# Two-stage hybrid sequence model with scan, attention and feed-forward layers

A Trainium2 kernel in Tile, and a series of changes to it. Each change is traced through the code, then its result is given.

The kernel runs two first-stage layers in `b1` (a state-space scan, cross attention, differential attention and gated branches) and then two second-stage layers in `b2` (latent attention and feed-forward blocks). `Stream` loads weight chunks by DMA and splits each into a float32r high part and low part, so that `mm3` forms a product from three PE matmuls per pair. `unit` accumulates one output block in a PSUM bank and queues its evacuation in `evq`; the next `flush()` runs it, while `tick()` advances the side generators that interleave other work. `Slots` hands out fixed SBUF tiles from a first-in, first-out Python list, and `Norm` takes sixteen of them for a layer norm that is centred early by a small matmul. Order between engines comes from the tracked reads and writes of each tile, in the order in which the code issues them.

## The inputs

The reference program's inputs, by name, type and shape:

~~~text
x: float32 [1, 256, 1024]
mem: float32 [1, 256, 1024]
positions: int32 [1, 256]
w_in: float32 [2, 1024, 14400]
conv_w: float32 [2, 5, 3072]
conv_b: float32 [2, 3072]
dt_bias: float32 [2, 2, 32]
a_log: float32 [2, 2, 32]
d_skip: float32 [2, 32]
ssd_norm_w: float32 [2, 2048]
diff_lam: float32 [2, 4, 64]
diff_norm_w: float32 [2, 128]
w_mem_kv: float32 [2, 1024, 2048]
w_br_ssd: float32 [2, 2048, 1024]
w_br_diff: float32 [2, 1024, 1024]
w_br_cross: float32 [2, 1024, 1024]
gate_b: float32 [2, 3, 1024]
w_out: float32 [2, 1024, 1024]
ln_g: float32 [2, 1024]
ln_b: float32 [2, 1024]
meta_tokens_2: float32 [16, 1024]
ffn1_w_up_2: float32 [2, 1024, 5632]
ffn1_w_down_2: float32 [2, 2816, 1024]
mix_w_in_2: float32 [2, 1024, 4000]
mix_b_gate_2: float32 [2, 2, 1024]
conv_w_2: float32 [2, 3, 512]
q_norm_g_2: float32 [2, 256]
w_uq_2: float32 [2, 256, 768]
kv_norm_g_2: float32 [2, 128]
w_ukv_2: float32 [2, 128, 1024]
w_br_conv_2: float32 [2, 512, 1024]
w_br_mla_2: float32 [2, 512, 1024]
w_o_2: float32 [2, 1024, 1024]
ffn2_w_up_2: float32 [2, 1024, 5632]
ffn2_w_down_2: float32 [2, 2816, 1024]
ln_g_2: float32 [2, 3, 1024]
ln_b_2: float32 [2, 3, 1024]
~~~

## The kernel

This version passes the check below. Parts that the changes do not touch are left out, as marked.

~~~python
import math
from contextlib import ExitStack
import numpy as np
import concourse.bass as bass
import concourse.tile as tile
from concourse import mybir
from concourse._compat import with_exitstack
F32 = mybir.dt.float32
R32 = mybir.dt.float32r
I32 = mybir.dt.int32
AF = mybir.ActivationFunctionType
ALU = mybir.AluOpType
AX = mybir.AxisListType
PSUM = bass.MemoryType.PSUM
DRAM = bass.MemoryType.DRAM
P = 128
WB, SB, AHEAD, NU = 3, 4, 300, 4
POOL = {"B": 2, "C": 2, "xs": 2, "z": 2, "chb": 3}
UPN, MID, NCHB = 4, 5, 4
S1 = 256
NM = 16
S2 = S1 + NM
SX = S2 + 2
KD = 8
DEPTH = 2
ALPHA = (2 * DEPTH) ** 0.25
EPS = 1e-5
RMS_EPS = 1e-6
OZ, OXS, OB, OC, ODT = 0, 2048, 4096, 4608, 5120
ODQ, ODK, ODV, ODG, OCQ, OCG, OGL = 5184, 6208, 7232, 8256, 9280, 10304, 11328
NF = 22
def plan_first(layer):
    out = []
    def cols(key, name, ranges, k0=0, k1=KD):
        out.append((key, [(name, layer, kt, ranges) for kt in range(k0, k1)]))
    def wide(key, name, c0, half):
        for q in range(4):
            cols((key, half, q), name, [(c0 + half * 512, 512)], 2 * q, 2 * q + 2)
# ... lines 39 to 45 left out
    for j in range(16):
        cols(("xs", j), "w_in", [(OXS + j * P, P)])
    for half in range(2):
        wide("mv", "w_mem_kv", 1024, half)
# ... lines 50 to 78 left out
    def cols(key, name, ranges, k0=0, k1=KD):
        out.append((key, [(name, layer, kt, ranges) for kt in range(k0, k1)]))
    def ffn(n):
        for j in range(NF):
            cols(("up%d" % n, 0, j), "ffn%d_w_up_2" % n, [(j * P, P)])
            cols(("up%d" % n, 1, j), "ffn%d_w_up_2" % n, [((NF + j) * P, P)])
        for m in range(KD):
            for q, (a, b) in enumerate(((0, 8), (8, 16), (16, 22))):
                cols(("dn%d" % n, m, q), "ffn%d_w_down_2" % n, [(m * P, P)], a, b)
# ... lines 88 to 117 left out
PLANS = [plan_first(0), plan_first(1), plan_second(0), plan_second(1)]
def chunk_cols(chunk):
    return sum(n for _, _, _, ranges in chunk[1] for _, n in ranges)
def offsets(sizes):
    o, at = {}, 0
    for name, n in sizes:
        o[name] = at
        at += n
    o["_n"] = at
    return o
# ... lines 128 to 130 left out
CST = offsets([("ident", P), ("mL", P), ("mU", P), ("sA", P), ("sB", P), ("o512", P), ("o1024", P),
# ... lines 132 to 137 left out
    def put(name, a):
        dst, o = (c, CST) if name in CST else (c2, CST2)
        dst[:, o[name]:o[name] + a.shape[1]] = a
# ... lines 141 to 165 left out
class Slots:
    def __init__(self, pool, n, width, dtype, tag):
        self.dtype = dtype
        self.free_list = [pool.tile([P, width], dtype, tag=f"{tag}{i}", name=f"{tag}{i}") for i in range(n)]
    def get(self):
        return self.free_list.pop(0)
    def put(self, *ts):
        self.free_list.extend(ts)
class Pair:
    def __init__(self, h, l):
        self.h, self.l = h, l
def on_pool(key):
    if key[0] in ("up1", "up2"):
        return key[2] < UPN and key[1] == 1
    return key[-1] % POOL[key[0]] == 1 if key[0] in POOL else False
class Stream:
# ... lines 182 to 192 left out
    def load(self):
        i = self.loaded
        d, off, n, _ = self.at[i]
        w = self.pool.tile([P, 1024], F32, tag="w", name=f"w{i}", bufs=WB)
        self.nc.sync.dma_start(w[:, :n], self.drams[d][off:off + P * n].rearrange("(p c) -> p c", c=n))
        self.w[i] = w
        self.loaded += 1
    def split(self):
# ... lines 201 to 205 left out
        h = self.pool.tile([P, 1024], R32, tag="wh", name=f"wh{i}", bufs=SB)
        l = self.pool.tile([P, 1024], R32, tag="wl", name=f"wl{i}", bufs=SB)
        self.nc.scalar.activation(h[:, :n], w[:, :n], AF.Copy)
        (self.nc.gpsimd if on_pool(key) else self.nc.vector).tensor_tensor(l[:, :n], w[:, :n], h[:, :n].bitcast(F32), op=ALU.subtract)
        self.hl[i] = Pair(h, l)
        self.done += 1
    def get(self, key):
        i = self.i
        assert self.at[i][3] == key, (self.at[i][3], key)
        n = len(self.at)
        with self.tc.high_priority(offset=AHEAD):
            while self.done < min(i + 2, n):
                self.split()
            while self.loaded < min(i + 4, n):
                self.load()
        self.i += 1
        return self.hl.pop(i)
@with_exitstack
def kernel_body(ctx: ExitStack, tc: tile.TileContext, x_t, mem_t, meta_t, pos, prm1, prm2, cst, cst2,
                           w0, w1, w2, w3, out):
    nc = tc.nc
    V, A, G, T = nc.vector, nc.scalar, nc.gpsimd, nc.tensor
    const = ctx.enter_context(tc.tile_pool(name="const", bufs=1))
    wpool = ctx.enter_context(tc.tile_pool(name="wpool", bufs=4))
    psum = ctx.enter_context(tc.tile_pool(name="psum", bufs=1, space=PSUM))
    dram = ctx.enter_context(tc.tile_pool(name="dram", bufs=2, space=DRAM))
    def bank(tag, bufs):
        return psum.tile([P, 512], F32, tag=tag, name=tag, bufs=bufs)
    def mm():
        return bank("mm", 4)
    def sc():
        return bank("sc", 2)
    def tr():
        return bank("tr", 1)
    def pv():
        return bank("pv", 1)
    cs = const.tile([P, CST["_n"]], F32, name="cs")
    p1 = [const.tile([P, P1["lam"]], F32, name=f"p1_{l}") for l in range(DEPTH)]
    p2 = []
    def C(name, n=P):
        return cs[:, CST[name]:CST[name] + n]
    ident = C("ident")
    def c1(l, name, i=0, n=1):
        return p1[l][:, P1[name] + i:P1[name] + i + n]
    def c2(l, name, i=0, n=1):
        return p2[l][:, P2[name] + i:P2[name] + i + n]
    eps = const.tile([P, 4], F32, name="eps")
# ... lines 253 to 255 left out
    st = Stream(tc, wpool, PLANS, [w0, w1, w2, w3])
    with tc.high_priority(offset=3 * AHEAD):
        st.load()
    XR = Slots(const, 16, SX, R32, "xr")
    XH = [XR.get() for _ in range(KD)]
    XL = [XR.get() for _ in range(KD)]
    XW = Slots(const, 16, SX, R32, "xw").free_list
    def split_to(h, l, src):
        A.activation(h, src, AF.Copy)
        V.tensor_tensor(l, src, h.bitcast(F32), op=ALU.subtract)
    def mm3(ps, items, start=True, stop=True):
        n = len(items)
        for i, (w, x) in enumerate(items):
            T.matmul(ps, w.h, x.h, start=start and i == 0, stop=False)
            T.matmul(ps, w.h, x.l, start=False, stop=False)
            T.matmul(ps, w.l, x.h, start=False, stop=stop and i == n - 1)
    def wsl(w, c, n=P):
        return Pair(w.h[:, c:c + n], w.l[:, c:c + n])
    evq = []
    sides = []
    def flush():
        while evq:
            evq.pop(0)()
    def tick():
        for s in list(sides):
            for _ in range(s[1]):
                try:
                    next(s[0])
                except StopIteration:
                    sides.remove(s)
                    break
    def finish():
        while sides:
            tick()
    def until(cond):
        while not cond():
            assert sides
            tick()
    def unit(keys, xs, width, evac, mid=None):
        ps = mm()
        nk = len(xs)
        k = 0
        for key in keys:
            w = st.get(key)
            n = min(8, nk - k)
            items = [(wsl(w, i * P), xs[k + i]) for i in range(n)]
            if mid is not None:
                mm3(ps[:, :width], items[:MID], stop=False)
                mid()
                items = items[MID:]
            mm3(ps[:, :width], items, start=k == 0 and mid is None, stop=k + n == nk)
            k += n
        flush()
        evq.append(lambda: evac(ps))
        tick()
    def wide(key, half, xs, evac):
        ps = [mm(), mm()]
        for q in range(4):
# ... lines 314 to 324 left out
    class Norm:
        def __init__(self, slots, width, mul, eps_col, gb, X, c0=0, off=0):
            self.slots, self.width, self.mul, self.eps_col, self.gb = slots, width, mul, eps_col, gb
            self.off, self.to = off, slice(off, off + width)
            self.X, self.sl = X, slice(c0, c0 + width)
            self.own = [slots.get() for _ in range(KD + 8)]
            self.d = [t[:, :width] for t in self.own[:KD]]
            self.acc, self.sqa, self.dsum, self.cen, *self.sq = (t[:, :width] for t in self.own[KD:])
            self.cps = None
            for m in range(KD):
                G.tensor_tensor(self.d[m], X[m].h[:, self.sl].bitcast(F32), X[m].l[:, self.sl].bitcast(F32),
                                op=ALU.add)
        def centred(self, m):
            d, last = self.d, m == KD - 1
            s = self.sq[m % 4]
            E = V if last else G
            A.activation(s, d[m], AF.Square)
            if m == 0:
                self.first = s
            else:
                E.tensor_tensor(self.dsum, d[0] if m == 1 else self.dsum, d[m], op=ALU.add)
                E.tensor_tensor(self.sqa, self.first if m == 1 else self.sqa, s, op=ALU.add)
            if self.raw is not None:
                r = self.raw[m]
                g = self.gb(m)[:, 0:1]
                A.activation(r.h[:, self.to], d[m], AF.Copy, scale=g)
                V.scalar_tensor_tensor(r.l[:, self.to], d[m], g, r.h[:, self.to].bitcast(F32),
                                       op0=ALU.mult, op1=ALU.subtract)
            if m == KD - 2:
                A.activation(eps[:, 3:4], s[:, 0:1], AF.Sqrt)
        def evac(self, m, ps):
            d, p, cen = self.d, ps[:, :self.width], self.cen
            def shift(m):
                V.scalar_tensor_tensor(d[m], d[m], self.mul, cen, op0=ALU.mult, op1=ALU.subtract)
            if m < 2:
                V.scalar_tensor_tensor(d[m], d[m], self.mul, p, op0=ALU.mult, op1=ALU.add)
                if m == 1:
                    V.tensor_tensor(self.acc, d[0], d[1], op=ALU.add)
                return
            if m == 2:
                V.tensor_copy(cen, self.cps[:, :self.width])
                shift(2)
            V.tensor_tensor(d[m], d[m], p, op=ALU.add)
            if m == 2:
                for j in range(2):
                    V.tensor_tensor(d[j], d[j], cen, op=ALU.subtract)
                    self.centred(j)
            self.centred(m)
            if m < KD - 1:
                shift(m + 1)
        def run(self, keys_of, acts, raw):
            self.raw = raw
            w = self.width
            if raw is not None:
                c = slice(self.off + w, self.off + w + 2)
                for m in range(KD):
                    split_to(raw[m].h[:, c], raw[m].l[:, c], self.gb(m))
            for m in range(KD):
                unit(keys_of(m), acts, w, lambda ps, m=m: self.evac(m, ps))
                if m == 2:
                    self.cps = sc()
                    T.matmul(self.cps[:, :w], C("o256"), self.acc, start=True, stop=True)
            flush()
        def stats(self):
            w = self.width
            s1, s2 = sc(), sc()
            T.matmul(s1[:, :w], C("o1024"), self.dsum, start=True, stop=True)
            T.matmul(s2[:, :w], C("o1024"), self.sqa, start=True, stop=True)
            self.mean, self.rstd = self.acc, self.cen
            A.activation(self.dsum, s1[:, :w], AF.Square)
            V.tensor_copy(self.mean, s1[:, :w])
            V.tensor_tensor(self.rstd, s2[:, :w], self.dsum, op=ALU.subtract)
            A.activation(self.sqa, self.rstd, AF.Sqrt, bias=eps[:, self.eps_col:self.eps_col + 1])
            V.reciprocal(self.rstd, self.sqa)
        def fold(self, ps, c):
            n = self.off + self.width
            e = self.slots.get()
            V.scalar_tensor_tensor(e[:, self.to], self.mean, ps[:, n:n + 1], ps[:, self.to], op0=ALU.mult,
                                   op1=ALU.subtract, reverse1=True)
            V.tensor_copy(c, ps[:, n + 1:n + 2])
            if self.off:
                V.tensor_scalar(e[:, :self.off], ps[:, :self.off], c, None, op0=ALU.subtract)
            return e
        def normal(self, m, done, on_vector=False):
            d, gb = self.d[m], self.gb(m)
            (G if m >= 4 else V).tensor_tensor(d, d, self.mean, op=ALU.subtract)
            V.tensor_tensor(d, d, self.rstd, op=ALU.mult)
            if on_vector:
                V.tensor_scalar(d, d, gb[:, 0:1], gb[:, 1:2], op0=ALU.mult, op1=ALU.add)
            else:
                A.activation(d, d, AF.Identity, bias=gb[:, 1:2], scale=gb[:, 0:1])
            done(m, d)
        def close(self):
            self.slots.put(*self.own)
    with ExitStack() as b1:
        FP = b1.enter_context(tc.tile_pool(name="b1f", bufs=1))
        RS = Slots(FP, 16, S1, R32, "b1r")
        RS.put(*(t[:, :S1] for t in XW))
        FS = Slots(FP, 42, S1, F32, "b1s")
        tv = b1.enter_context(tc.tile_pool(name="b1v", bufs=1))
        cosT = FP.tile([P, S1], F32, name="cosT")
        sinT = FP.tile([P, S1], F32, name="sinT")
        nlam = FP.tile([P, DEPTH], F32, name="nlam")
        dnw = FP.tile([P, DEPTH], F32, name="dnw")
        tl = slice(NM, S2)
        def rope_tables(pool):
            ang, kk, rr = FS.get(), FS.get(), FS.get()
            pi = pool.tile([P, S1], I32, name="pi")
# ... lines 433 to 437 left out
            PH = float(np.float32(math.pi / 2))
            PL = math.pi / 2 - PH
            LIM = 3.1415925
# ... lines 441 to 449 left out
                V.tensor_scalar(rr, rr, LIM, -LIM, op0=ALU.min, op1=ALU.max)
                A.activation(dst, rr, AF.Sin)
            V.tensor_scalar(sinT, sinT, C("sgn", 1), None, op0=ALU.mult)
            FS.put(ang, kk, rr)
        def lambdas(l):
            li = 0.8 - 0.6 * math.exp(-0.3 * l)
            lq, lt, ls = FS.get(), FS.get(), FS.get()
            nc.sync.dma_start(lq, prm1[l][:, P1["lam"]:])
            for i in range(2):
                a, b = (lq[:, c:c + 64] for c in (128 * i, 128 * i + 64))
                V.tensor_tensor(lt[:, 64 * i:64 * i + 64], a, b, op=ALU.mult)
                V.reduce_sum(ls[:, i:i + 1], lt[:, 64 * i:64 * i + 64], axis=AX.X)
            A.activation(ls[:, 0:2], ls[:, 0:2], AF.Exp)
            V.tensor_tensor(nlam[:, l:l + 1], ls[:, 1:2], ls[:, 0:1], op=ALU.subtract)
            V.tensor_scalar(nlam[:, l:l + 1], nlam[:, l:l + 1], -li, None, op0=ALU.add)
            V.tensor_scalar(dnw[:, l:l + 1], c1(l, "dnw"), 1.0 - li, None, op0=ALU.mult)
            FS.put(lq, lt, ls)
        X1 = [Pair(XH[m][:, tl], XL[m][:, tl]) for m in range(KD)]
        norm = None
        for l in range(DEPTH):
            y = [None] * 16
            BT, CT = [None] * 4, [None] * 4
            mk = []
            silu = [None]
            with ExitStack() as pa:
                ap = pa.enter_context(tc.tile_pool(name=f"pa{l}", bufs=1))
                dttok = ap.tile([P, 2, P], F32, name="dttok")
                nfc = ap.tile([P, 2, 64], F32, name="nfc")
                boff = ap.tile([P, 64], F32, name="boff")
                scr = dram.tile([64, S1], F32, tag="scr", name="scr")
                cbs, xtok = {}, {}
                ready = {"dt": False, "y": 0}
                def ev_dt(ps):
                    u, e, w_, t_ = (FS.get() for _ in range(4))
                    sg = ap.tile([P, 1], F32, name="sg")
                    A.activation(u, ps[:, :S1], AF.Identity, bias=c1(l, "dtb"))
                    A.activation(e, u, AF.Abs)
                    A.activation(e, e, AF.Exp, scale=-1.0)
                    lambdas(l)
                    V.memset(sg, 1.0)
                    A.activation(sg[64:128], c1(l, "alog")[64:128], AF.Exp)
                    V.tensor_scalar(sg[64:128], sg[64:128], -1.0, None, op0=ALU.mult)
                    V.tensor_scalar(w_, e, 1.0, None, op0=ALU.add)
                    V.tensor_scalar(t_, w_, -1.0, None, op0=ALU.add)
                    V.tensor_tensor(e, e, t_, op=ALU.subtract)
                    V.reciprocal(t_, w_)
                    V.tensor_tensor(e, e, t_, op=ALU.mult)
# ... lines 497 to 502 left out
                def dt_gen():
# ... lines 504 to 520 left out
                    rows = ap.tile([64, S1], F32, name="rows")
# ... lines 522 to 543 left out
                def cb_gen():
                    for g in range(4):
# ... lines 546 to 548 left out
                        L = ap.tile([P, 2, P], F32, tag="cbL", name="cbL", bufs=2)
                        U = ap.tile([P, 2, P], F32, tag="cbU", name="cbU", bufs=2)
                        O = ap.tile([P, 2, P], F32, tag="cbO", name="cbO", bufs=2)
# ... lines 552 to 561 left out
                def xt_gen():
                    for g in range(4):
                        while ready["y"] < 4 * g - 4:
                            yield
                        xt = ap.tile([P, 2, 512], F32, tag="xt", name="xt", bufs=2)
# ... lines 567 to 576 left out
                def ssd_gen():
                    fbs = {}
                    last_silu = silu[0].ins
                    def fetch(j):
                        if j < 16:
                            f = ap.tile([P, 2, 2, S1], F32, tag="fb", name="fb", bufs=2)
                            nc.sync.dma_start(f, scr.rearrange("(d h) q -> d h q", d=2)[:, 2 * j:2 * j + 2, :]
                                              .partition_broadcast(P))
                            fbs[j] = f
# ... lines 586 to 597 left out
                    for j in range(16):
# ... lines 599 to 601 left out
                        L, U, O = cbs[g]
                        fb = fbs.pop(j)
                        gs = []
                        for i in range(2):
                            h = 2 * j + i
                            ar = ap.tile([P, 2, P], F32, tag="ar", name="ar", bufs=2)
                            eo = ap.tile([P, 2, P], F32, tag="eo", name="eo", bufs=2)
                            W = ap.tile([P, 2, P], F32, tag="W", name="W", bufs=2)
                            gt = ap.tile([P, 2, S1], F32, tag="gt", name="gt", bufs=4)
# ... lines 611 to 632 left out
                            if i == 0:
                                yield
                        fetch(j + 2)
                        if j:
                            products(j - 1)
                        Gs[j] = gs
                        yield
                    products(15)
                def ev_bc(ps, which, j):
                    t = FS.get()
                    ev_conv(ps, 16 + 4 * (which == "C") + j, t)
                    (BT if which == "B" else CT)[j] = t
                def ev_xs(ps, j):
                    t = FS.get()
                    ev_conv(ps, j, t)
                    y[j] = t
                mr = [Pair(RS.get(), RS.get()) for _ in range(KD)]
                mi = tv.tile([P, KD, S1], F32, tag="dv", name="mi")
                for a, b in ((0, 2), (2, 4), (4, 8)):
                    with tc.high_priority(offset=3 * AHEAD if l == 0 else 0):
                        nc.sync.dma_start(mi[:, a:b, :], mem_t[:, a:b, :])
                        for m in range(a, b):
                            split_to(mr[m].h, mr[m].l, mi[:, m, :])
                        if st.done == 0:
                            st.split()
                if l == 0:
                    xi = tv.tile([P, KD, S1], F32, tag="mv", name="xi")
                    nc.sync.dma_start(cs, cst)
                    nc.sync.dma_start(p1[0], prm1[0][:, :P1["lam"]])
                    for a, b in ((0, 4), (4, 8)):
                        nc.sync.dma_start(xi[:, a:b, :], x_t[:, a:b, :])
                    mt = ap.tile([P, KD, NM], F32, name="mt")
                    for m in range(KD):
                        split_to(X1[m].h, X1[m].l, xi[:, m, :])
                    rope_tables(ap)
                def ev_mk(ps):
                    t = FS.get()
                    with tc.high_priority(offset=AHEAD):
                        A.activation(t, ps[:, :S1], AF.Copy)
                    mk.append(t)
                for m in range(KD):
                    unit([("mk", m)], mr, S1, ev_mk)
                if l == 0:
                    nc.sync.dma_start(mt, meta_t)
                    nc.sync.dma_start(p1[1], prm1[1][:, :P1["lam"]])
                if norm is not None:
                    flush()
                    norm.close()
                    norm = None
                unit([("dt",)], X1, S1, ev_dt)
                sides.append((dt_gen(), 1))
# ... lines 684 to 687 left out
                for j in range(16):
                    unit([("xs", j)], X1, S1, lambda ps, j=j: ev_xs(ps, j))
                flush()
                if l == 0:
# ... lines 692 to 697 left out
                mv = tv.tile([P, KD, S1], F32, tag="mv", name="mv").rearrange("p (a b) c -> p a (b c)", a=2)
                def ev_mv(ps, half):
                    for t in range(2):
                        A.activation(mv[:, t, half * 512:half * 512 + 512], ps[t], AF.Copy)
                for half in range(2):
                    wide("mv", half, mr, lambda ps, half=half: ev_mv(ps, half))
# ... lines 704 to 707 left out
                def ev_cq(ps):
                    t = FS.get()
                    A.activation(t, ps[:, :S1], AF.Copy)
                    cq.append(t)
                for m in range(KD):
                    unit([("cq", m)], X1, S1, ev_cq)
                v = tv.tile([P, KD, S1], F32, tag="dv", name="v").rearrange("p (a b) c -> p a (b c)", a=2)
                def ev_dv(ps, half):
                    for t in range(2):
                        A.activation(v[:, t, half * 512:half * 512 + 512], ps[t], AF.Copy)
                for half in range(2):
                    wide("dv", half, X1, lambda ps, half=half: ev_dv(ps, half))
                flush()
                finish()
            with ExitStack() as pb:
                bp = pb.enter_context(tc.tile_pool(name=f"pb{l}", bufs=1))
                FX = Slots(bp, 10, S1, F32, f"b1x{l}_")
                extra = {id(t) for t in FX.free_list}
                FS.free_list = FS.free_list + FX.free_list
                oc = [None] * KD
                exps = [None]
                def softmax(ps, n, scale, tag):
                    v_ = ps[:, :n * S1].rearrange("p (a b) -> p a b", b=S1)
                    mx = bp.tile([P, 2], F32, tag="mx", name="mx", bufs=2)
                    ss = bp.tile([P, 2], F32, tag="ss", name="ss", bufs=2)
                    pm = bp.tile([P, n, S1], F32, tag=tag, name=tag, bufs=2)
                    V.reduce_max(mx[:, :n], v_, axis=AX.X)
                    V.tensor_scalar(mx[:, :n], mx[:, :n], -scale, None, op0=ALU.mult)
                    for c in range(n):
                        exps[0] = A.activation(pm[:, c, :], v_[:, c, :], AF.Exp, bias=mx[:, c:c + 1], scale=scale,
                                               accum_out=ss[:, c:c + 1])
                    V.reciprocal(ss[:, :n], ss[:, :n])
                    return pm, ss
                def turned(wt, wc, qt):
                    t = tr()
                    for kt in range(2):
                        T.transpose(t[:, kt * P:kt * P + P], wc[:, kt * P:kt * P + P], ident)
                    A.activation(wt[:, :, qt * P:qt * P + P], t[:, :S1].rearrange("p (a b) -> p a b", b=P), AF.Copy)
                def cross_gen():
                    turn, out_of = None, []
# ... lines 748 to 757 left out
                    for n in range(10):
                        h, qt = n // 2, n % 2
                        wc = None
                        if n < 8:
# ... lines 762 to 766 left out
                            wc = bp.tile([P, S1], F32, tag="wcc", name="wcc", bufs=2)
# ... lines 768 to 770 left out
                        if turn is not None:
                            g, q_, w_ = turn
                            if q_ == 0:
                                wts[g] = bp.tile([P, 2, S1], F32, tag="wtc", name="wtc", bufs=2)
                            turned(wts[g], w_, q_)
                            if q_ == 1:
                                FS.put(cq[2 * g], cq[2 * g + 1], mk[2 * g], mk[2 * g + 1])
                        turn = (h, qt, wc) if n < 8 else None
                        yield
                    weights(3)
                qs, ks, kl = [None] * KD, [None] * KD, [None] * KD
                HALF = (slice(0, 64), slice(64, 128))
                def ev_rope(ps, h, is_k):
                    t, sw = FS.get(), FS.get()
                    A.activation(t, ps[:, :S1], AF.Copy)
                    for i in range(4):
                        a, b = 32 * i, 32 * (i ^ 1)
                        nc.sync.dma_start(sw[a:a + 32, :], t[b:b + 32, :])
                    V.tensor_tensor(t, t, cosT, op=ALU.mult)
                    G.tensor_tensor(sw, sw, sinT, op=ALU.mult)
                    V.tensor_tensor(t, t, sw, op=ALU.add)
                    name = "ks" if is_k else "qs"
                    o = bp.tile([P, 2, S1], R32, tag=name, name=name, bufs=2)
                    low = bp.tile([P, 2, S1], R32, tag="kl", name="kl", bufs=2) if is_k else o
                    for c in range(2):
                        a, b = HALF[c], HALF[1 - c]
                        high = o[a, c, :]
                        A.activation(high, t[a, :], AF.Copy)
                        V.tensor_tensor(low[a if is_k else b, c, :], t[a, :], high.bitcast(F32), op=ALU.subtract)
                        if is_k:
                            A.activation(o[b, c, :], t[a, :], AF.Copy)
                            G.tensor_tensor(low[b, c, :], t[a, :], high.bitcast(F32), op=ALU.subtract)
                    if is_k:
                        ks[h], kl[h] = o, low
                    else:
                        qs[h] = o
                    FS.put(t, sw)
                od, vd = [None] * KD, [None] * KD
                def diff_gen():
                    turn, heads, squares = None, [], []
                    while ks[0] is None:
                        yield
                    for _ in range(2):
                        yield
                    for n in range(2 * KD + 3):
                        h, qt = n // 2, n % 2
                        while h < KD and ks[h] is None:
                            yield
                        nxt = None
                        if h < KD:
                            ps = sc()
                            q_ = slice(qt * P, qt * P + P)
                            for c in range(2):
                                o = ps[:, c * S1:c * S1 + S1]
                                T.matmul(o, qs[h][:, c, q_], ks[h][:, c, :], start=True, stop=False)
                                T.matmul(o, qs[h][:, c, q_], kl[h][:, c, :], start=False, stop=True)
                            pm, ss = softmax(ps, 2, 0.125, "pm")
                            V.tensor_tensor(ss[:, 1:2], ss[:, 1:2], nlam[:, l:l + 1], op=ALU.mult)
                            wc = bp.tile([P, S1], F32, tag="wc", name="wc", bufs=2)
                            V.tensor_scalar(wc, pm[:, 0, :], ss[:, 0:1], None, op0=ALU.mult)
                            V.scalar_tensor_tensor(wc, pm[:, 1, :], ss[:, 1:2], wc, op0=ALU.mult, op1=ALU.add)
                            nxt = (h, qt, wc)
                        if squares:
                            g, q = squares.pop(0)
                            ps = pv()
                            T.matmul(ps[:, :S1], C("o128"), q, start=True, stop=True)
                            V.tensor_copy(q, ps[:, :S1])
                            vd[g] = q
                        if heads:
                            g, wt = heads.pop(0)
                            ps = pv()
                            for kt in range(2):
                                T.matmul(ps[:, :S1], v[:, kt, g * P:g * P + P], wt[:, kt, :], start=kt == 0, stop=kt == 1)
                            od[g], q = FS.get(), FS.get()
                            V.tensor_copy(od[g], ps[:, :S1])
                            A.activation(q, ps[:, :S1], AF.Square)
                            squares.append((g, q))
                        if turn is not None:
                            g, q_, w_ = turn
                            if q_ == 0:
                                cur = bp.tile([P, 2, S1], F32, tag="wt", name="wt", bufs=2)
                            turned(cur, w_, q_)
                            if q_ == 1:
                                heads.append((g, cur))
                        turn = nxt
                        yield
                    assert not (turn or heads or squares)
                def diff_norm():
                    for h in range(KD):
                        V.reciprocal(vd[h], vd[h])
                        V.tensor_tensor(od[h], od[h], vd[h], op=ALU.mult)
                        FS.put(vd[h])
                        yield
                gate2 = [None] * KD
                def ev_graw(ps, m):
                    gate2[m] = FS.get()
                    A.activation(gate2[m], ps[:, :S1], AF.Identity, bias=c1(l, "gb", 2 * KD + m))
# ... lines 868 to 877 left out
                ysq = bp.tile([P, S1], F32, name="ysq")
                rst = bp.tile([P, S1], F32, name="rst")
                first = [None]
                def ev_silu(ps):
                    s = FS.get()
                    with tc.issue_after(last_act[0]):
                        silu[0] = A.activation(s, ps[:, :S1], AF.Silu)
                    return s
# ... lines 886 to 905 left out
                def ev_cg(ps, m):
                    s = ev_silu(ps)
                    V.tensor_tensor(s, s, oc[m], op=ALU.mult)
                    yc[m] = Pair(RS.get(), RS.get())
                    split_to(yc[m].h, yc[m].l, s)
                    FS.put(oc[m], s)
                def ev_dg(ps, m):
                    s = ev_silu(ps)
                    V.scalar_tensor_tensor(s, od[m], dnw[:, l:l + 1], s, op0=ALU.mult, op1=ALU.mult)
                    yd[m] = Pair(RS.get(), RS.get())
                    split_to(yd[m].h, yd[m].l, s)
                    FS.put(od[m], s)
# ... lines 918 to 928 left out
                def ev_gate(ps, i, m):
                    gate[0] = FS.get()
                    A.activation(gate[0], ps[:, :S1], AF.Sigmoid, bias=c1(l, "gb", i * KD + m))
                def ev_brc(ps, m):
                    acc[m] = gate2[m]
                    with tc.issue_after(silu[0].ins):
                        A.activation(acc[m], acc[m], AF.Sigmoid)
                    V.tensor_tensor(acc[m], acc[m], ps[:, :S1], op=ALU.mult)
# ... lines 937 to 941 left out
                def ev_brd(ps, m):
                    s = gate[0]
                    V.tensor_tensor(s, s, ps[:, :S1], op=ALU.mult)
                    G.tensor_tensor(acc[m], acc[m], s, op=ALU.add)
                    FS.put(s)
# ... lines 947 to 958 left out
                def ev_gate0(ps, m):
                    ev_gate(ps, 0, m)
                    V.tensor_tensor(gate[0], gate[0], rst, op=ALU.mult)
                def ev_brs(ps, m):
                    s = gate[0]
                    V.tensor_tensor(s, s, ps[:, :S1], op=ALU.mult)
                    V.tensor_tensor(acc[m], acc[m], s, op=ALU.add)
                    FS.put(s)
# ... lines 967 to 990 left out
    with ExitStack() as b2:
        FP = b2.enter_context(tc.tile_pool(name="b2f", bufs=1))
        RS = Slots(FP, 2 * NF - 16, SX, R32, "b2r")
        tp = b2.enter_context(tc.tile_pool(name="b2t", bufs=2))
        FS = Slots(FP, 44, S2, F32, "b2s")
        cs2 = FP.tile([P, CST2["_n"]], F32, name="cs2")
        G.dma_start(cs2, cst2)
        for l in range(DEPTH):
            t = FP.tile([P, P2["_n"]], F32, name=f"p2_{l}")
            G.dma_start(t, prm2[l])
            p2.append(t)
        def C2(name):
            return cs2[:, CST2[name]:CST2[name] + S2]
        kT = FP.tile([P, 8, S2], F32, name="kT")
        cols = FP.tile([P, 8], F32, name="cols")
        vtok = FP.tile([P, 3, 512], F32, name="vtok")
        ub = FP.tile([P, 2 + S2], F32, name="ub")
        V.memset(ub[:, 0:2], 0.0)
        X2 = [Pair(XH[m], XL[m]) for m in range(KD)]
        def body(pairs, width=S2, c0=0):
            return [Pair(p_.h[:, c0:c0 + width], p_.l[:, c0:c0 + width]) for p_ in pairs]
        def step(keys_of, acts, width, mul, eps_col, gb, users, c0=0, off=0):
            nonlocal X2
            old = X2
            n = Norm(FS, width, mul, eps_col, gb, old, c0, off)
            n.run(keys_of, body(acts, width), old if users else None)
            for p_ in acts:
                RS.put(p_.h, p_.l)
            if not users:
                n.stats()
                def final(m, d):
                    nc.sync.dma_start(out[:, m, :], d)
                for m in range(KD):
                    n.normal(m, final, m % 2 == 1)
                return
            X2 = [Pair(RS.get(), RS.get()) for _ in range(KD)]
            raw = body(old, off + width + 2)
            todo = []
            def early(ps, i, ev):
                e, c = n.fold(ps, cols[:, i:i + 1]), cols[:, i:i + 1]
                def rest():
                    G.tensor_tensor(e[:, n.to], e[:, n.to], n.rstd, op=ALU.mult)
                    ev(e, c)
                todo.append(rest)
            for i, (key, ev) in enumerate(users):
                unit([key], raw, off + width + 2, lambda ps, i=i, ev=ev: early(ps, i, ev), n.stats if i == 0 else None)
            flush()
            for m in range(KD):
                n.normal(m, lambda m, d: split_to(X2[m].h[:, n.to], X2[m].l[:, n.to], d))
                if off:
                    A.activation(X2[m].h[:, :off], old[m].h[:, :off].bitcast(F32), AF.Copy)
                    A.activation(X2[m].l[:, :off], old[m].l[:, :off].bitcast(F32), AF.Copy)
            for f_ in todo:
                f_()
# ... lines 1045 to 1047 left out
        class Ffn:
            def __init__(self, n, width=S2):
                self.u, self.d, self.w = "up%d" % n, "dn%d" % n, width
                self.h = [None] * NF
            def gate(self, src, j, bias=0.0):
                self.s = FS.get()
                A.activation(self.s[:, :self.w], src, AF.Silu, bias=bias)
# ... lines 1055 to 1065 left out
                def gate(j):
                    def ev(e, c):
                        self.gate(e[:, :self.w], j, c)
                        FS.put(e)
                    return ((self.u, 0, j), ev)
                def up(j):
                    def ev(e, c):
                        self.up(e[:, :self.w], j, c)
                        FS.put(e)
                    return ((self.u, 1, j), ev)
# ... lines 1076 to 1083 left out
            def down(self, l, ln_i, users):
                step(lambda m: [(self.d, m, q) for q in range(3)], self.h, self.w, 2 * ALPHA, 1,
                     lambda m: c2(l, "lngb", 16 * ln_i + 2 * m, 2), users)
        class Mixer:
            def __init__(self, l):
                self.l, self.c0 = l, NM if l == DEPTH - 1 else 0
                self.lat, self.yv = {}, []
                self.units = [(j, i) for j in range(4) for i in range(3)]
            def latent(self, name, src, bias):
                t, q = FS.get(), FS.get()
                A.activation(t, src, AF.Identity, bias=bias)
                A.activation(q, src, AF.Square, bias=bias)
                self.lat[name] = (t, q)
            def users(self):
                def lat(key, name):
                    def ev(e, c):
                        self.latent(name, e[:, :S2], c)
                        FS.put(e)
                    return (key, ev)
                def kr(e, c):
# ... lines 1104 to 1110 left out
                    FS.put(e, t, u)
                def chb(j, i):
                    def ev(e, c):
                        self.chb(j, i, e[:, self.c0 if i == 2 else 0:S2], c)
                        FS.put(e)
                    return (("chb", j, i), ev)
                return [lat(("ckv",), "kv"), lat(("cq2", 0), "q0"), lat(("cq2", 1), "q1"), (("kr",), kr)] + [
                    chb(j, i) for j, i in self.units[:NCHB]]
            def chb(self, j, i, src, bias=0.0):
                if i == 0:
                    self.hold = FS.get()
# ... lines 1122 to 1130 left out
            def conv(self, j, src, bias=0.0):
                V.scalar_tensor_tensor(ub[:, 2:], src, bias, self.hold, op0=ALU.add, op1=ALU.mult)
                o, w = self.hold, lambda k: c2(self.l, "cw", 3 * j + k)
                A.activation(o, ub[:, 2:], AF.Copy, scale=w(2))
                for k in (1, 0):
                    V.scalar_tensor_tensor(o, ub[:, k:k + S2], w(k), o, op0=ALU.mult, op1=ALU.add)
# ... lines 1137 to 1154 left out
            def run(self, users):
                l, lat = self.l, self.lat
                c0, W = self.c0, S2 - self.c0
                X, XQ = body(X2), body(X2, W, c0)
# ... lines 1159 to 1190 left out
                pa = tp.tile([NM, 8, NM], F32, tag="pa", name="pa", bufs=1) if c0 == 0 else None
                def meta_gen():
# ... lines 1193 to 1195 left out
                    sa = tp.tile([NM, 8, NM], F32, tag="sa", name="sa", bufs=1)
                    ma = tp.tile([NM, 8], F32, tag="ma", name="ma", bufs=1)
# ... lines 1198 to 1211 left out
                def mla_gen():
# ... lines 1213 to 1215 left out
                    def scores(h):
                        pbs = []
                        for b, (q0, n, m0) in enumerate(((16, 144, 128), (144, 272, 0))):
                            ps = sc()
                            T.matmul(ps[:, :n], qT[h][:, q0:q0 + P], kT[:, h, 0:n], start=True, stop=True)
                            s = tp.tile([P, S2], F32, tag=f"s{b}", name=f"s{b}", bufs=2)
                            sm = tp.tile([P, 2], F32, tag="sm", name="sm", bufs=4)
# ... lines 1223 to 1232 left out
                    def turns(h, pbs):
                        sb, sc_ = pbs
                        p0 = tp.tile([NM, S2], F32, tag="p0", name="p0", bufs=2)
                        p1_ = tp.tile([P, 384], F32, tag="p1", name="p1", bufs=2)
# ... lines 1237 to 1247 left out
                        return p0, p1_
                    def values(h, p0, p1_, po):
                        i = h % 2
                        d = slice(64 * i, 64 * i + 64)
# ... lines 1252 to 1275 left out
                def ev_gate(ps, i, m):
                    gate[m] = FS.get()
                    A.activation(gate[m][:, :W], ps[:, :W], AF.Sigmoid, bias=c2(l, "gb", i * KD + m))
# ... lines 1279 to 1324 left out
def pack(plan, arrays):
    parts = []
    for key, segs in plan:
        cols = [arrays[name][layer][kt * P:(kt + 1) * P, a:a + n] for name, layer, kt, ranges in segs for a, n in ranges]
        parts.append(np.concatenate(cols, axis=1).reshape(-1))
    return np.concatenate(parts)
def feature_tiles(a):
    t, d = a.shape
    return np.ascontiguousarray(a.T.reshape(d // P, P, t).transpose(1, 0, 2))
def columns(a):
    return a.reshape(-1, P).T
def between(g, b):
    return np.stack([columns(g), columns(b)], axis=2).reshape(P, -1)
def kernel(**inputs):
# ... lines 1339 to 1370 left out
    args = [nc.dram_tensor(k, v.shape, mybir.dt.from_np(v.dtype), kind="ExternalInput").ap()
            for k, v in arrays.items()]
    out = nc.dram_tensor("out_t", (P, KD, S1), F32, kind="ExternalOutput").ap()
# ... lines 1374 to 1379 left out
~~~

## The check

Each version is built for the chip and then run in the instruction-level simulator with its race detector on. The run must end, and the outputs must be finite and agree with the reference within bounds. A version can fail by a data race (a PSUM bank conflict among them), a semaphore race, a deadlock, NaN or inf, wrong values, a read of memory that it has not written, or a refusal by the build. The simulator fills memory that was never written with NaN and refuses most reads of bytes that still belong to an earlier tile. Tile gives a tile its slot at its first write; tiles of one tag take their slots in the order in which the code first writes them, while other ready work may be reordered; a deadlock over slots is found when the kernel is built.

## Change 1, to the kernel above

~~~diff
--- before.py
+++ after.py
@@ -240,7 +240,7 @@
     def pv():
         return bank("pv", 1)
     cs = const.tile([P, CST["_n"]], F32, name="cs")
-    p1 = [const.tile([P, P1["lam"]], F32, name=f"p1_{l}") for l in range(DEPTH)]
+    p1 = [const.tile([P, P1["_n"]], F32, name=f"p1_{l}") for l in range(DEPTH)]
     p2 = []
     def C(name, n=P):
         return cs[:, CST[name]:CST[name] + n]
@@ -453,17 +453,16 @@
             FS.put(ang, kk, rr)
         def lambdas(l):
             li = 0.8 - 0.6 * math.exp(-0.3 * l)
-            lq, lt, ls = FS.get(), FS.get(), FS.get()
-            nc.sync.dma_start(lq, prm1[l][:, P1["lam"]:])
+            lt, ls = FS.get(), FS.get()
             for i in range(2):
-                a, b = (lq[:, c:c + 64] for c in (128 * i, 128 * i + 64))
-                V.tensor_tensor(lt[:, 64 * i:64 * i + 64], a, b, op=ALU.mult)
+                V.tensor_tensor(lt[:, 64 * i:64 * i + 64], c1(l, "lam", 128 * i, 64), c1(l, "lam", 128 * i + 64, 64),
+                                op=ALU.mult)
                 V.reduce_sum(ls[:, i:i + 1], lt[:, 64 * i:64 * i + 64], axis=AX.X)
             A.activation(ls[:, 0:2], ls[:, 0:2], AF.Exp)
             V.tensor_tensor(nlam[:, l:l + 1], ls[:, 1:2], ls[:, 0:1], op=ALU.subtract)
             V.tensor_scalar(nlam[:, l:l + 1], nlam[:, l:l + 1], -li, None, op0=ALU.add)
             V.tensor_scalar(dnw[:, l:l + 1], c1(l, "dnw"), 1.0 - li, None, op0=ALU.mult)
-            FS.put(lq, lt, ls)
+            FS.put(lt, ls)
         X1 = [Pair(XH[m][:, tl], XL[m][:, tl]) for m in range(KD)]
         norm = None
         for l in range(DEPTH):
@@ -658,7 +657,7 @@
                 if l == 0:
                     xi = tv.tile([P, KD, S1], F32, tag="mv", name="xi")
                     nc.sync.dma_start(cs, cst)
-                    nc.sync.dma_start(p1[0], prm1[0][:, :P1["lam"]])
+                    nc.sync.dma_start(p1[0], prm1[0])
                     for a, b in ((0, 4), (4, 8)):
                         nc.sync.dma_start(xi[:, a:b, :], x_t[:, a:b, :])
                     mt = ap.tile([P, KD, NM], F32, name="mt")
@@ -674,7 +673,7 @@
                     unit([("mk", m)], mr, S1, ev_mk)
                 if l == 0:
                     nc.sync.dma_start(mt, meta_t)
-                    nc.sync.dma_start(p1[1], prm1[1][:, :P1["lam"]])
+                    nc.sync.dma_start(p1[1], prm1[1])
                 if norm is not None:
                     flush()
                     norm.close()
@@ -721,7 +720,7 @@
                 finish()
             with ExitStack() as pb:
                 bp = pb.enter_context(tc.tile_pool(name=f"pb{l}", bufs=1))
-                FX = Slots(bp, 10, S1, F32, f"b1x{l}_")
+                FX = Slots(bp, 8, S1, F32, f"b1x{l}_")
                 extra = {id(t) for t in FX.free_list}
                 FS.free_list = FS.free_list + FX.free_list
                 oc = [None] * KD
@@ -790,16 +789,15 @@
                     G.tensor_tensor(sw, sw, sinT, op=ALU.mult)
                     V.tensor_tensor(t, t, sw, op=ALU.add)
                     name = "ks" if is_k else "qs"
-                    o = bp.tile([P, 2, S1], R32, tag=name, name=name, bufs=2)
-                    low = bp.tile([P, 2, S1], R32, tag="kl", name="kl", bufs=2) if is_k else o
+                    o = bp.tile([P, 2, S1], R32, tag=name, name=name, bufs=3)
+                    low = bp.tile([P, S1], R32, tag="kl", name="kl", bufs=3) if is_k else None
                     for c in range(2):
                         a, b = HALF[c], HALF[1 - c]
-                        high = o[a, c, :]
-                        A.activation(high, t[a, :], AF.Copy)
-                        V.tensor_tensor(low[a if is_k else b, c, :], t[a, :], high.bitcast(F32), op=ALU.subtract)
+                        A.activation(o[a, c, :], t[a, :], AF.Copy)
                         if is_k:
                             A.activation(o[b, c, :], t[a, :], AF.Copy)
-                            G.tensor_tensor(low[b, c, :], t[a, :], high.bitcast(F32), op=ALU.subtract)
+                        V.tensor_tensor(low[a, :] if is_k else o[b, c, :], t[a, :], o[a, c, :].bitcast(F32),
+                                        op=ALU.subtract)
                     if is_k:
                         ks[h], kl[h] = o, low
                     else:
@@ -808,10 +806,6 @@
                 od, vd = [None] * KD, [None] * KD
                 def diff_gen():
                     turn, heads, squares = None, [], []
-                    while ks[0] is None:
-                        yield
-                    for _ in range(2):
-                        yield
                     for n in range(2 * KD + 3):
                         h, qt = n // 2, n % 2
                         while h < KD and ks[h] is None:
@@ -823,7 +817,7 @@
                             for c in range(2):
                                 o = ps[:, c * S1:c * S1 + S1]
                                 T.matmul(o, qs[h][:, c, q_], ks[h][:, c, :], start=True, stop=False)
-                                T.matmul(o, qs[h][:, c, q_], kl[h][:, c, :], start=False, stop=True)
+                                T.matmul(o, qs[h][HALF[c], c, q_], kl[h][HALF[c], :], start=False, stop=True)
                             pm, ss = softmax(ps, 2, 0.125, "pm")
                             V.tensor_tensor(ss[:, 1:2], ss[:, 1:2], nlam[:, l:l + 1], op=ALU.mult)
                             wc = bp.tile([P, S1], F32, tag="wc", name="wc", bufs=2)
~~~

The change keeps the lambda columns in `p1`, cuts `FX` to eight slots, halves `kl` and its matmul's contraction, raises the `qs`, `ks` and `kl` buffers from two to three, and drops `diff_gen`'s initial waits. Two things are to be checked: whether `FS.free_list` still covers every `FS.get()`, and whether `qs[h][HALF[c], c, q_]` and `kl[h][HALF[c], :]` pair high queries with the matching low keys.

`FS` has 42 tiles and `FX` now adds 8. `lambdas` takes two slots and returns both; its columns come from `p1[l]`, loaded at full width by `nc.sync.dma_start(p1[0], prm1[0])` and its twin. The lists needed after `cross_gen`, `y` (16) and `oc`, `od`, `vd`, `gate2` (8 each), come to 48 of 50.

For queries `o[a, c, :]` is the high part; `kl` keeps the low key of half `c` on rows `HALF[c]`. The second matmul adds high query times low key, so the pairing is right.

Its stationary operand sits on partitions 0-63 for `c` 0 and 64-127 for `c` 1, which are two row tiles. Both write all 128 partitions of one `sc()` tile, columns 0-255 and 256-511 of a single 2 KiB bank. The Trainium skill's page "PSUM — Partial Sum Buffer" states that different row tiles cannot access one bank at the same time and that software must synchronise them. Here no completion wait separates them, and the full-height matmul in between adds none. The two writes race on the bank.

Verdict: it fails with a data race.

Result: the version failed with a data race.

~~~text
PsumBankConflict: PSUM bank conflict (core 0): PE WRITE(sc_3015) and the earlier PE WRITE(sc_3015) both use PSUM bank 4, partitions 0-31, and nothing orders them: the earlier instruction is PE instruction #1492 and engine PE is only synchronized with PE instructions through #1470. PSUM collision: two Tensor Engine matmuls from different row tiles (stationary operands at SBUF partitions 0 and 64, tiling mode 64x128) write the same PSUM bank quadrant (partitions 0-127 and 0-127) without ordering. The PE array runs different row tiles of one tiling mode concurrently; on trn2 this is NRT error 1004 (PSUM_COLLISION) at 4 or more fp32 columns per matmul and silently wrong sums at 1-2 columns. Order the two with a semaphore wait, or put them on different banks. (neuron-cc's scheduler fences such pairs, in a pass concourse does not run; Tile serializes the accesses to each PSUM bank.)
[cut]
~~~

## Change 2, to the kernel above

~~~diff
--- before.py
+++ after.py
@@ -259,6 +259,9 @@
     XR = Slots(const, 16, SX, R32, "xr")
     XH = [XR.get() for _ in range(KD)]
     XL = [XR.get() for _ in range(KD)]
+    csum = const.tile([P, S2], R32, name="csum")
+    o256 = const.tile([P, P], R32, name="o256")
+    A.activation(o256, C("o256"), AF.Copy)
     XW = Slots(const, 16, SX, R32, "xw").free_list
     def split_to(h, l, src):
         A.activation(h, src, AF.Copy)
@@ -359,7 +362,7 @@
             if m < 2:
                 V.scalar_tensor_tensor(d[m], d[m], self.mul, p, op0=ALU.mult, op1=ALU.add)
                 if m == 1:
-                    V.tensor_tensor(self.acc, d[0], d[1], op=ALU.add)
+                    V.tensor_tensor(csum[:, :self.width], d[0], d[1], op=ALU.add)
                 return
             if m == 2:
                 V.tensor_copy(cen, self.cps[:, :self.width])
@@ -383,7 +386,7 @@
                 unit(keys_of(m), acts, w, lambda ps, m=m: self.evac(m, ps))
                 if m == 2:
                     self.cps = sc()
-                    T.matmul(self.cps[:, :w], C("o256"), self.acc, start=True, stop=True)
+                    T.matmul(self.cps[:, :w], o256, csum[:, :w], start=True, stop=True)
             flush()
         def stats(self):
             w = self.width
@@ -405,11 +408,11 @@
             if self.off:
                 V.tensor_scalar(e[:, :self.off], ps[:, :self.off], c, None, op0=ALU.subtract)
             return e
-        def normal(self, m, done, on_vector=False):
+        def normal(self, m, done, sub=None, mul=None, affine=None):
             d, gb = self.d[m], self.gb(m)
-            (G if m >= 4 else V).tensor_tensor(d, d, self.mean, op=ALU.subtract)
-            V.tensor_tensor(d, d, self.rstd, op=ALU.mult)
-            if on_vector:
+            (sub or (G if m >= 4 else V)).tensor_tensor(d, d, self.mean, op=ALU.subtract)
+            (mul or V).tensor_tensor(d, d, self.rstd, op=ALU.mult)
+            if affine is V:
                 V.tensor_scalar(d, d, gb[:, 0:1], gb[:, 1:2], op0=ALU.mult, op1=ALU.add)
             else:
                 A.activation(d, d, AF.Identity, bias=gb[:, 1:2], scale=gb[:, 0:1])
@@ -721,7 +724,7 @@
                 finish()
             with ExitStack() as pb:
                 bp = pb.enter_context(tc.tile_pool(name=f"pb{l}", bufs=1))
-                FX = Slots(bp, 10, S1, F32, f"b1x{l}_")
+                FX = Slots(bp, 8, S1, F32, f"b1x{l}_")
                 extra = {id(t) for t in FX.free_list}
                 FS.free_list = FS.free_list + FX.free_list
                 oc = [None] * KD
@@ -1021,7 +1024,7 @@
                 def final(m, d):
                     nc.sync.dma_start(out[:, m, :], d)
                 for m in range(KD):
-                    n.normal(m, final, m % 2 == 1)
+                    n.normal(m, final, G if m >= 3 else V, V, V if m % 3 == 1 else A)
                 return
             X2 = [Pair(RS.get(), RS.get()) for _ in range(KD)]
             raw = body(old, off + width + 2)
~~~

The change computes the norm's centring matmul from new float32r tiles `o256` and `csum`, cuts `FX` from ten slots to eight, and spreads the final `normal` steps over engines by index. Two things are to be checked: whether `cs` has been loaded when the activation that fills `o256` reads it, and whether `FS.free_list` with eight extra slots still covers every `FS.get()`.

`A.activation(o256, C("o256"), AF.Copy)` now stands near the top of `kernel_body`, right after `o256` is declared and before `b1` is entered. `C("o256")` is a slice of `cs`. The load of that tile is `nc.sync.dma_start(cs, cst)`, inside the layer loop under `if l == 0:`, beside the allocation of `xi`.

Dependencies follow the order in which the code issues instructions. The activation's read of `cs` comes first, with no load ahead of it to wait for. The DMA comes later, as a write that must wait until that read is over, so reordering cannot put the load in front. ScalarE copies bytes of `cs` that hold nothing yet, and the simulator stops at that read. On a chip `o256` would keep leftover bytes, and every centring matmul would multiply `csum` by them.

`FX` gives 8 tiles beside the 42 of `FS`, 50 in all. A shortage would surface in `self.free_list.pop(0)` as the code is traced, and slot counts do not alter what the early activation reads.

Verdict: it reads memory that it has not written, or goes out of bounds.

Result: the version read memory that it had not written, or went out of bounds.

~~~text
RuntimeError: Attempt to read data for sbuf tensor cs_66 (id: 6) accessed memory that's uninitialized
~~~

## Change 3, to the kernel above

~~~diff
--- before.py
+++ after.py
@@ -240,7 +240,7 @@
     def pv():
         return bank("pv", 1)
     cs = const.tile([P, CST["_n"]], F32, name="cs")
-    p1 = [const.tile([P, P1["lam"]], F32, name=f"p1_{l}") for l in range(DEPTH)]
+    p1 = [const.tile([P, P1["_n"]], F32, name=f"p1_{l}") for l in range(DEPTH)]
     p2 = []
     def C(name, n=P):
         return cs[:, CST[name]:CST[name] + n]
@@ -658,7 +658,7 @@
                 if l == 0:
                     xi = tv.tile([P, KD, S1], F32, tag="mv", name="xi")
                     nc.sync.dma_start(cs, cst)
-                    nc.sync.dma_start(p1[0], prm1[0][:, :P1["lam"]])
+                    nc.sync.dma_start(p1[0], prm1[0])
                     for a, b in ((0, 4), (4, 8)):
                         nc.sync.dma_start(xi[:, a:b, :], x_t[:, a:b, :])
                     mt = ap.tile([P, KD, NM], F32, name="mt")
@@ -674,7 +674,7 @@
                     unit([("mk", m)], mr, S1, ev_mk)
                 if l == 0:
                     nc.sync.dma_start(mt, meta_t)
-                    nc.sync.dma_start(p1[1], prm1[1][:, :P1["lam"]])
+                    nc.sync.dma_start(p1[1], prm1[1])
                 if norm is not None:
                     flush()
                     norm.close()
@@ -721,7 +721,7 @@
                 finish()
             with ExitStack() as pb:
                 bp = pb.enter_context(tc.tile_pool(name=f"pb{l}", bufs=1))
-                FX = Slots(bp, 10, S1, F32, f"b1x{l}_")
+                FX = Slots(bp, 8, S1, F32, f"b1x{l}_")
                 extra = {id(t) for t in FX.free_list}
                 FS.free_list = FS.free_list + FX.free_list
                 oc = [None] * KD
@@ -790,16 +790,15 @@
                     G.tensor_tensor(sw, sw, sinT, op=ALU.mult)
                     V.tensor_tensor(t, t, sw, op=ALU.add)
                     name = "ks" if is_k else "qs"
-                    o = bp.tile([P, 2, S1], R32, tag=name, name=name, bufs=2)
-                    low = bp.tile([P, 2, S1], R32, tag="kl", name="kl", bufs=2) if is_k else o
+                    o = bp.tile([P, 2, S1], R32, tag=name, name=name, bufs=3)
+                    low = bp.tile([P, S1], R32, tag="kl", name="kl", bufs=3) if is_k else None
                     for c in range(2):
                         a, b = HALF[c], HALF[1 - c]
-                        high = o[a, c, :]
-                        A.activation(high, t[a, :], AF.Copy)
-                        V.tensor_tensor(low[a if is_k else b, c, :], t[a, :], high.bitcast(F32), op=ALU.subtract)
+                        A.activation(o[a, c, :], t[a, :], AF.Copy)
                         if is_k:
                             A.activation(o[b, c, :], t[a, :], AF.Copy)
-                            G.tensor_tensor(low[b, c, :], t[a, :], high.bitcast(F32), op=ALU.subtract)
+                        V.tensor_tensor(low[a, :] if is_k else o[b, c, :], t[a, :], o[a, c, :].bitcast(F32),
+                                        op=ALU.subtract)
                     if is_k:
                         ks[h], kl[h] = o, low
                     else:
@@ -808,10 +807,6 @@
                 od, vd = [None] * KD, [None] * KD
                 def diff_gen():
                     turn, heads, squares = None, [], []
-                    while ks[0] is None:
-                        yield
-                    for _ in range(2):
-                        yield
                     for n in range(2 * KD + 3):
                         h, qt = n // 2, n % 2
                         while h < KD and ks[h] is None:
@@ -823,7 +818,7 @@
                             for c in range(2):
                                 o = ps[:, c * S1:c * S1 + S1]
                                 T.matmul(o, qs[h][:, c, q_], ks[h][:, c, :], start=True, stop=False)
-                                T.matmul(o, qs[h][:, c, q_], kl[h][:, c, :], start=False, stop=True)
+                                T.matmul(o, qs[h][HALF[c], c, q_], kl[h][HALF[c], :], start=False, stop=True)
                             pm, ss = softmax(ps, 2, 0.125, "pm")
                             V.tensor_tensor(ss[:, 1:2], ss[:, 1:2], nlam[:, l:l + 1], op=ALU.mult)
                             wc = bp.tile([P, S1], F32, tag="wc", name="wc", bufs=2)
~~~

The change widens `p1` and its loads, cuts `FX` to eight slots, halves `kl` and its matmul's contraction, gives `qs`, `ks` and `kl` three buffers, and removes `diff_gen`'s initial waits. Two things are to be checked: whether `FS.free_list` still covers every `FS.get()` with `diff_gen` starting earlier, and whether the `HALF[c]` slices of `qs[h]` and `kl[h]` supply the needed correction term.

`FS` holds 42 tiles and `FX` adds 8. Without its opening waits `diff_gen` still stops at `while h < KD and ks[h] is None:` for each head, and takes two slots per head at trip `2h + 3`. Once `cross_gen` has returned `cq` and `mk`, the lists `y` (16), `oc`, `od`, `vd` and `gate2` (8 each) need 48 of the 50.

`kl[h][HALF[c], :]` is the low key of half `c`, and `qs[h][HALF[c], c, q_]` the high query on the same 64 rows. Their product is the needed correction; the first matmul already covers both query parts against the high key.

Those 64 rows start at partition 0 for `c` 0 and at 64 for `c` 1. The two correction matmuls thus use different row tiles, yet both write partitions 0-127 of the same `sc()` tile: 512 fp32 columns, one bank. The Trainium skill's PSUM page leaves the synchronisation of such writes to software. Both run on PE, with a full-height matmul between them and no wait on the first one's completion.

Verdict: it fails with a data race.

Result: the version failed with a data race.

~~~text
PsumBankConflict: PSUM bank conflict (core 0): PE WRITE(sc_3016) and the earlier PE WRITE(sc_3016) both use PSUM bank 4, partitions 0-31, and nothing orders them: the earlier instruction is PE instruction #1492 and engine PE is only synchronized with PE instructions through #1470. PSUM collision: two Tensor Engine matmuls from different row tiles (stationary operands at SBUF partitions 0 and 64, tiling mode 64x128) write the same PSUM bank quadrant (partitions 0-127 and 0-127) without ordering. The PE array runs different row tiles of one tiling mode concurrently; on trn2 this is NRT error 1004 (PSUM_COLLISION) at 4 or more fp32 columns per matmul and silently wrong sums at 1-2 columns. Order the two with a semaphore wait, or put them on different banks. (neuron-cc's scheduler fences such pairs, in a pass concourse does not run; Tile serializes the accesses to each PSUM bank.)
[cut]
~~~
